# A change to a kernel

A Trainium2 kernel in Tile. Each change is traced through the code before it is run; then its result is given, and at the end why.

## The inputs

From the reference program:

~~~python
D_MODEL = 1024
BATCH = 1
SEQ = 256
DEPTH = 1
GRID_W = 64
CTX_LEN = 256
EPS = 1e-6
GLA_HEADS = 4
GLA_DK = 64
GLA_DV = 128
GLA_RANK = 16
GLA_TAU = 16.0
GLA_CHUNK = 64
GLA_QK_W = GLA_HEADS * GLA_DK
GLA_V_W = GLA_HEADS * GLA_DV
MLA_HEADS = 8
MLA_Q_RANK = 256
MLA_KV_RANK = 128
MLA_NOPE = 64
MLA_ROPE = 32
MLA_V = 64
MLA_QK = MLA_NOPE + MLA_ROPE
MLA_SCALE = MLA_QK ** -0.5
ROPE_BASE = 10000.0
Q_BLOCK = 128
N_EXPERTS = 32
TOP_K = 4
D_FF = 1024
SWIGLU_LIMIT = 7.0
SWIGLU_ALPHA = 1.702
IN_SPLITS = (GLA_QK_W, GLA_QK_W, GLA_V_W, GLA_V_W, GLA_RANK, GLA_RANK,
             MLA_Q_RANK, MLA_KV_RANK, MLA_ROPE, D_MODEL, D_MODEL)
D_IN = sum(IN_SPLITS)
kernel_name = "hybrid_gla_mla_moe_diffusion_block"
~~~

The reference program's inputs, by name, type and shape:

~~~text
x: float32 [1, 256, 1024]
c: float32 [1, 1024]
ctx: float32 [1, 256, 1024]
c_ctx: float32 [1024]
w_mod: float32 [1, 1024, 6144]
b_mod: float32 [1, 6144]
g_pre_mix: float32 [1, 1024]
g_post_mix: float32 [1, 1024]
g_pre_ffn: float32 [1, 1024]
g_post_ffn: float32 [1, 1024]
w_in: float32 [1, 1024, 4032]
gla_w_a2_f: float32 [1, 16, 256]
gla_b_a_f: float32 [1, 256]
gla_w_a2_b: float32 [1, 16, 256]
gla_b_a_b: float32 [1, 256]
gla_g_norm: float32 [1, 128]
mla_g_q: float32 [1, 256]
mla_w_uq: float32 [1, 256, 768]
mla_g_kv: float32 [1, 128]
mla_w_uk: float32 [1, 128, 512]
mla_w_uv: float32 [1, 128, 512]
w_br_gla: float32 [1, 512, 1024]
w_br_mla: float32 [1, 512, 1024]
w_out: float32 [1, 1024, 1024]
router_w: float32 [1, 1024, 32]
router_b: float32 [1, 32]
w_gate: float32 [1, 32, 1024, 1024]
b_gate: float32 [1, 32, 1024]
w_up: float32 [1, 32, 1024, 1024]
b_up: float32 [1, 32, 1024]
w_down: float32 [1, 32, 1024, 1024]
b_down: float32 [1, 32, 1024]
~~~

## The kernel

This version passes the check below. Parts that the changes do not touch are left out, as marked.

~~~python
from contextlib import ExitStack
import concourse.bass as bass
import concourse.tile as tile
from concourse import mybir
from concourse.bass import ds, ts
from concourse._compat import with_exitstack
F32 = mybir.dt.float32
F32R = mybir.dt.float32r
BF16 = mybir.dt.bfloat16
I32 = mybir.dt.int32
U32 = mybir.dt.uint32
AF = mybir.ActivationFunctionType
ALU = mybir.AluOpType
PSUM = bass.MemoryType.PSUM
D = 1024
EPS = 1e-6
NE = 32
SLOTS = 64
MORE = 32
EB = 2
# ... lines 21 to 30 left out
def _cols(table):
    at, n = {}, 0
    for name, w in table:
        at[name] = (n, w)
# ... lines 35 to 40 left out
class Ring:
    def __init__(self, nc, sources, follow=None):
        self.nc, self.sources, self.follow = nc, sources, follow
        self.pools, self.slots = [], 0
        self.loaded, self.issued, self.taken, self.freed = {}, 0, 0, 0
        self.order, self.last = [], None
    def add(self, pool, tag, bufs, times=1):
        self.order += [(pool, tag, bufs)] * times
        self.slots = len(self.order)
    def pump(self, most=None):
        last = min(len(self.sources), self.freed + self.slots, self.issued + (most or len(self.sources)))
        while self.issued < last:
            i = self.issued
            pool, tag, bufs = self.order[i % self.slots]
            shape, src = self.sources[i]
# ... lines 56 to 64 left out
    def take(self):
        v = self.loaded.pop(self.taken)
        self.taken += 1
        return v
# ... lines 69 to 71 left out
class Slots:
    def __init__(self, nc, pool, plan):
        self.nc, self.pool, self.plan = nc, pool, list(plan)
        self.views, self.slot, self.last = {}, {}, {}
        self.busy = set()
    def pump(self, most=None):
        left = []
        waiting = set(self.busy)
        for name, tag, shape, src in self.plan:
            if tag in waiting or most == 0:
                waiting.add(tag)
# ... lines 83 to 86 left out
            waiting.add(tag)
# ... lines 88 to 94 left out
    def take(self, name):
        return self.views.pop(name)
# ... lines 97 to 100 left out
def block_kernel(ctx: ExitStack, tc: tile.TileContext, a, out):
# ... lines 102 to 107 left out
    const = ctx.enter_context(tc.tile_pool(name="const", bufs=1))
    ring_z = ctx.enter_context(tc.tile_pool(name="ring_z", bufs=1))
    ring_a = ctx.enter_context(tc.tile_pool(name="ring_a", bufs=1))
# ... lines 111 to 138 left out
    ring = Slots(nc, ring_a, [(n, "wa" + t, *loads[n]) for n, t in plan])
    def follow(ins, prev):
        if prev is not None:
            tc.add_manual_dep(ins.ins, prev.ins.name,
                              mybir.DependencyInfo(mybir.DependencyClass.NoSync, mybir.DependencyReason.DATA),
                              reason="in the order of use")
    src = []
    for e in range(NE):
        for n in ("w_gate", "w_up", "w_down"):
            for c in range(2):
# ... lines 149 to 151 left out
                elif e == NE - 1 and n == "w_up":
                    shape, w = rows_of(a[n][e], c)
# ... lines 154 to 157 left out
    def ahead(pool, tag, dma):
        moe.add(pool, tag, 1)
        moe.last = dma
# ... lines 161 to 166 left out
    def mm(o, l, r, start, stop):
        nc.tensor.matmul(o, l, r, start=start, stop=stop)
# ... lines 169 to 177 left out
    def zbank(name, shape=(128, 512)):
        return psz.tile(list(shape), F32, tag="z", bufs=4, name=name)
    def bank(name, shape=(128, 512)):
        return ps.tile(list(shape), F32, tag="b", bufs=3, name=name)
    def mbank(name, shape=(128, 512)):
        return ps.tile(list(shape), F32, tag="m", bufs=1, name=name)
    ws_cm, wsp = pool("ws")
    pre_cm, pre = pool("pre")
    def C(name):
        if name in CST:
            o, w = CST[name]
            return cst[:, o:o + w]
        o, w = TAB[name]
        return tab[:, o:o + w]
    def ptile(name, shape, dt=F32):
        return pre.tile(shape, dt, tag=name, name=name)
# ... lines 194 to 212 left out
    hs = [[p.tile([128, 8, 256], F32R, tag=f"h{i}" + t, name=f"h{i}" + t) for t in "hl"] for i, p in enumerate((hxp, pre))]
# ... lines 214 to 247 left out
    one = const.tile([128, 32], F32, name="one")
    nc.vector.memset(one, 1.0)
    sums = ring_z.tile([128, 4096], F32, tag="wz0", name="sums")
    low = sums[:, 2048:].rearrange("p (i s n) -> p i s n", i=2, s=2)
    sums = dict(f=sums[:, :2048], g=sums[:, 2048:])
    def mod_part(name, jj, done=True):
        c, acc, first = int(name[1]), sums[name[0]], name[1] == "0" and jj == 0
# ... lines 255 to 257 left out
        for n in range(2):
            v, to = w[:, ts(n, 1024)], acc[:, ts(n, 1024)]
# ... lines 260 to 272 left out
        for jj in range(4):
            nc.tensor.transpose(pt[:, jj], ms[:, ts(jj, 128)], C("ident"))
# ... lines 275 to 286 left out
    def split(src, p, tag, bufs=2, w=1024, eng=None):
        shape = list(src.shape)
# ... lines 289 to 291 left out
        hi, lo = (p.tile([128, w], F32R, tag=tag + t, bufs=bufs, name=tag + t)[:, :n] for t in "hl")
        if len(shape) == 3:
            hi = hi.rearrange("p (a b) -> p a b", a=shape[1])
            lo = lo.rearrange("p (a b) -> p a b", a=shape[1])
# ... lines 296 to 300 left out
        for _ in range(n):
# ... lines 302 to 325 left out
        for half in range(2):
# ... lines 327 to 337 left out
    def modulated(k):
# ... lines 339 to 345 left out
        for i in range(2):
            hi, lo = (v[:, k] for v in hs[i])
            nc.vector.tensor_sub(lo, t[:, i], hi.bitcast(F32))
    for s in range(4):
# ... lines 350 to 352 left out
        for g in range(2):
            p = bank(f"pht{s}{g}", (128, 4, 128))
            for k in range(4):
                nc.tensor.transpose(p[:, k], xt[s][:, ts(4 * g + k, 128)], C("ident"))
            to = xnT(s // 2, 4 * g, 4)[:, :, ts(s % 2, 128)]
# ... lines 358 to 360 left out
    def weights(k):
        if k % 2 == 0:
            parts[k // 2] = [wsp.tile([128, 2, 512], F32R, tag="ws" + t, bufs=2, name="ws" + t) for t in "hl"]
        hi, lo = (t[:, k % 2] for t in parts[k // 2])
        nc.scalar.copy(hi, w0[:, k])
        yield
        nc.vector.tensor_sub(lo, w0[:, k], hi.bitcast(F32))
        yield
# ... lines 369 to 427 left out
    for _ in z:
# ... lines 429 to 479 left out
    def cols_steps(w, c, outs, eng=None):
        hi, lo = split(w[:, :, ts(c, 128)], wsp, "ws", eng=eng)
# ... lines 482 to 487 left out
        for _ in cols_steps(w, c, outs):
            pass
    def tok_steps(w, c0, n, outs, j0, step, per_bank=1):
        hi, lo = split(w[:, j0:j0 + step, c0:c0 + n], wsp, "ws")
        yield
        for jj in range(step):
# ... lines 494 to 501 left out
    def work():
# ... lines 503 to 515 left out
        w2 = ring.take("p2")
# ... lines 517 to 606 left out
            nc.tensor.transpose(p[:, k], pe[:, ts(k, 128)], C("ident"))
# ... lines 608 to 629 left out
                nc.tensor.transpose(p[:, k, ts(s, 128)], zk[:, s, ts(k, 128)], C("ident"))
# ... lines 631 to 653 left out
        nc.scalar.activation(pe, p, AF.Exp, bias=mx[:, 0:1], accum_out=mx[:, 1:2])
# ... lines 655 to 681 left out
        for d, jj in ((0, 0), (1, 1)):
# ... lines 683 to 698 left out
    sel = const.tile([128, 32], BF16, name="selb")
# ... lines 700 to 702 left out
    bias = sums["f"].rearrange("p (a b) -> p a b", a=2)
# ... lines 704 to 722 left out
        for _ in range(n):
# ... lines 724 to 728 left out
        for _ in range(pool):
# ... lines 730 to 761 left out
    def decays(t):
        p = bank(f"p_cum{t}", (128, 2, 2, 128))
        for d in range(2):
            for pr in range(2):
                mm(p[:, d, pr], la[:, t, 256 * d + 128 * pr:256 * d + 128 * pr + 128],
                   C("cumb" if d else "cumf"), True, True)
# ... lines 768 to 770 left out
        nc.scalar.activation(e2, p, AF.Exp, scale=-1.0)
        p = bank(f"p_rev{t}", (128, 2, 256))
        for d in range(2):
            mm(p[:, d], C("revb" if d else "revf"), la[:, t, 256 * d:256 * d + 256], True, True)
# ... lines 775 to 778 left out
        for c in range(2):
            r = slice(64 * c, 64 * c + 64)
            nc.vector.tensor_mul(kx[t][c][r], er[r], zk[r, t:t + 1].to_broadcast([64, 2, 256]))
        return e1, e2
    ee = [decays(0)]
    Q(1, "g1:0")
    ee.append(decays(1))
# ... lines 786 to 788 left out
    Q(1, "g1:1")
    def states(i):
        ps_ = []
        for d in range(2):
# ... lines 793 to 795 left out
            ps_.append((p, c))
        for d, (p, c) in enumerate(ps_):
            last = 64 * (c % 2) + (63 if d == 0 else 0)
            for pr in range(2):
                nc.vector.scalar_tensor_tensor(st[:, c + 1 - 2 * d, d, pr], st[:, c, d, pr],
                                               ee[c // 2][0][:, d, pr, last:last + 1], p[:, d, pr],
                                               op0=ALU.mult, op1=ALU.add)
    def queries(t):
        for d in range(2):
            for i in range(2):
                r = slice(64 * i, 64 * i + 64)
# ... lines 807 to 817 left out
    pos, ats, ons, ros = {}, {}, {}, {}
    def scores(t, d):
        if d == 0:
            pos[t] = bank(f"po{t}", (128, 4, 128))
        for pr in range(2):
            p = bank(f"p_at{t}{d}{pr}", (128, 2, 128))
            mm(p, ee[t][1][:, d, pr], qx[d][:, pr].rearrange("p a b -> p (a b)"), True, True)
            at = ats[pr] = gla.tile([128, 2, 128], F32, tag="at", bufs=2, name=f"at{t}{d}{pr}")
            m = C("cumb" if d else "cumf")
            nc.vector.scalar_tensor_tensor(at, p, 16.0, m.unsqueeze(1).to_broadcast([128, 2, 128]),
                                           op0=ALU.mult, op1=ALU.mult)
    def inner(t, d):
        for pr in range(2):
            for i in range(2):
                hd = 2 * pr + i
                mm(pos[t][:, hd], ats[pr][:, i], gv[:, t, ts(hd, 128)], d == 0 and hd == 0, False)
    def outer(t):
        po = pos[t]
# ... lines 836 to 842 left out
    def norm(t):
# ... lines 844 to 846 left out
        for hd in range(4):
            nc.scalar.activation(ons[t][:, hd], pos[t][:, hd], AF.Square, accum_out=so[:, hd:hd + 1])
        rstd(ros[t], so, 128)
    def normed_o(t):
        nc.vector.tensor_mul(ons[t], pos[t], ros[t].unsqueeze(2).to_broadcast([128, 4, 128]))
    def outputs(t):
        p = bank(f"p_og{t}", (128, 4, 128))
        for hd in range(4):
            nc.tensor.transpose(p[:, hd], ons[t][:, hd], C("ident"))
        o32 = gla.tile([128, 4, 128], F32, tag="er", bufs=2, name=f"o32{t}")
        def store():
            nc.vector.scalar_tensor_tensor(o32, p, P("gnorm"), sg[:, :, ts(t, 128)], op0=ALU.mult, op1=ALU.mult)
            nc.scalar.copy(og[0][:, :, ts(t, 128)], o32)
            nc.vector.tensor_sub(og[1][:, :, ts(t, 128)], o32, og[0][:, :, ts(t, 128)].bitcast(F32))
        later.append(store)
# ... lines 862 to 869 left out
    Q(1, "g2:0")
    norm(0)
    scores(1, 0)
    Q(1, "g2:1")
# ... lines 874 to 887 left out
    nc.vector.tensor_scalar(ltb, C("revbc"), 16.0, None, op0=ALU.mult)
    nc.vector.memset(oneb, 1.0)
    nc.vector.tensor_copy(sel, C("sel"))
    Q(1, pool=2)
    ring.done("g2")
    fA, fB = mods
    p = zbank("p_rc")[:, :32]
    for j in range(8):
        mm(p, fB[:, 0, j:j + 1].to_broadcast([128, 128]), rw[:, j], j == 0, j == 7)
    Q(1, pool=2)
    nc.vector.tensor_add(rb, rb, p)
    nc.vector.tensor_mul(rw, rw, fA[:, 0].unsqueeze(2).to_broadcast([128, 8, 32]))
# ... lines 900 to 906 left out
    ahead(ring_b, "wb0", None)
# ... lines 908 to 910 left out
    for _ in pool_steps:
        pass
    ahead(ring_b, "wb1", None)
    ring.done("g3")
# ... lines 915 to 920 left out
    def row_all(dst, k, mk):
        for n in range(2):
            p = mk("p_row")
            g = 32 * (2 * k + n)
            mm(p, C("ident")[:, g:g + 1].to_broadcast([128, 128]), rows, True, True)
            nc.scalar.copy(dst[:, ts(n, 512)], p)
    late = ctx.enter_context(tc.tile_pool(name="late", bufs=1, side="right", reuse_waits="tile"))
    op_cm, opl = pool("outp", side="right", reuse_waits="tile")
    bd = late.tile([128, D], F32, name="bd")
    nc.sync.dma_start(bd[:32], a["b_down"])
    x1 = late.tile([128, 2, D], F32, name="x1")
    for t in range(2):
        nc.sync.dma_start(x1[:, t], a["x"][ts(t, 128)])
    gta = opl.tile([128, D], F32, name="gta")
    meh = opl.tile([128, 8, 256], F32R, name="meh")
    mel = opl.tile([128, 8, 256], F32R, name="mel")
    for b, o, name in ((1, om, "w_br_mla"), (0, og, "w_br_gla")):
        w = w_br.pop(name, None) or ring.take(name)
        for c in range(4):
            hi, lo = w_br.pop(4 * (1 - b) + c, None) or split(w[:, :, ts(c, 256)], wsp, "ws")
            p = zbank(f"p_br{c}{b}", (128, 2, 256))
            for i in range(2):
                for k in range(4):
                    mm3(p[:, i], (hi[:, k, ts(i, 128)], lo[:, k, ts(i, 128)]),
# ... lines 945 to 947 left out
            with tc.issue_after(last_e.ins):
                nc.scalar.activation(v, v, AF.Sigmoid)
            nc.vector.tensor_mul(v, v, p)
            if b == 0:
                nc.vector.tensor_add(v, v, zm[1][:, 2 * c:2 * c + 2])
                nc.scalar.copy(meh[:, 2 * c:2 * c + 2], v)
                nc.vector.tensor_sub(mel[:, 2 * c:2 * c + 2], v, meh[:, 2 * c:2 * c + 2].bitcast(F32))
        ring.done(name)
        if b:
            ahead(ring_b, "wb2", None)
            ahead(ring_z, "wz0", None)
    row_all(gta, 0, mbank)
    comb = late.tile([128, 2, 32], F32, name="comb")
    maskb = late.tile([128, 2, 32], BF16, name="maskb")
    posm = late.tile([128, 2, 32], F32, name="posm")
    mx = late.tile([128, 2, 8], F32, name="mx")
    ix = late.tile([128, 2, 8], U32, name="ix")
    ixf = late.tile([128, 2, 4], F32, name="ixf")
    iota = C("iota")
    sx = late.tile([128, 8], F32, name="sx")
    rx = late.tile([128, 8], F32, name="rx")
    r2 = [late.tile([128, 1], F32, name=f"r2_{t}") for t in range(2)]
    zero = late.tile([128, 1], BF16, name="zero")
    nc.vector.memset(zero, 0.0)
    eq = [late.tile([128, 32, 4], F32, name=f"eq{t}") for t in range(2)]
    sm = [late.tile([128, 8], F32, name=f"sm{t}") for t in range(2)]
    def softmax(t, step):
        v = sm[t]
        if step == 0:
            nc.vector.tensor_scalar(v[:, 4:5], mx[:, t, 0:1], -1.0, None, op0=ALU.mult)
            nc.scalar.activation(v[:, 0:4], mx[:, t, 0:4], AF.Exp, bias=v[:, 4:5], accum_out=v[:, 5:6])
        else:
            nc.vector.reciprocal(v[:, 6:7], v[:, 5:6])
            nc.vector.tensor_scalar(v[:, 0:4], v[:, 0:4], v[:, 6:7], None, op0=ALU.mult)
            nc.vector.tensor_mul(eq[t], eq[t], v[:, 0:4].unsqueeze(1).to_broadcast([128, 32, 4]))
            nc.vector.tensor_reduce(comb[:, t], eq[t], axis=mybir.AxisListType.X, op=ALU.add)
    wo = [ring.take("wo0"), ring.take("wo1")]
    pos = [[zbank(f"p_out{t}{n}") for n in range(2)] for t in range(2)]
# ... lines 986 to 988 left out
    def part(k):
        if k not in parts:
            src = wo[k // 4][:, k % 4]
            if k in (4, 5):
                hi, lo = (pre.tile([128, 1024], F32R, tag=("om", "og")[k - 4] + n, name=f"wo{k}{n}") for n in "hl")
                nc.scalar.copy(hi, src)
                nc.vector.tensor_sub(lo, src, hi.bitcast(F32))
                parts[k] = hi, lo
            else:
                parts[k] = split(src, wsp, "ws")
        return parts[k]
    def out_mm(k, t, n):
        hi, lo = part(k)
        mm3(pos[t][n], (meh[:, k, ts(t, 128)], mel[:, k, ts(t, 128)]), (hi[:, ts(n, 512)], lo[:, ts(n, 512)]),
            k == 0, k == 7)
    def rstd2(dst, h):
        nc.vector.tensor_scalar(dst, h[:, 0:1], h[:, 1:2], EPS, op0=ALU.add, op1=ALU.add)
        nc.gpsimd.tensor_tensor(dst, dst, C("nhalf")[:, :1], op=ALU.pow)
    vs, hTs = {}, {}
    def normed(t, n):
        if n == 0:
            vs[t] = opl.tile([128, D], F32, tag="v", bufs=2, name=f"v{t}")
        v = vs[t]
        nc.scalar.activation(v[:, ts(n, 512)], pos[t][n], AF.Square, scale=D ** -0.5, accum_out=sx[:, 2 * t + n:2 * t + n + 1])
        if n == 1:
            rstd2(rx[:, t:t + 1], sx[:, 2 * t:2 * t + 2])
        nc.vector.tensor_mul(v[:, ts(n, 512)], pos[t][n], gta[:, ts(n, 512)])
    def residual(t):
        v = vs[t]
        for n in range(2):
            nc.vector.scalar_tensor_tensor(x1[:, t, ts(n, 512)], v[:, ts(n, 512)], rx[:, t:t + 1], x1[:, t, ts(n, 512)],
                                           op0=ALU.mult, op1=ALU.add)
    def turned(t):
        hT = hTs[t] = opl.tile([128, 8, 128], F32, tag="hT", bufs=2, name=f"h2T{t}")
        ps_ = [bank(f"p_h2T{t}{g}", (128, 4, 128)) for g in range(2)]
        for g in range(2):
            for k in range(4):
                nc.tensor.transpose(ps_[g][:, k], x1[:, t, ts(4 * g + k, 128)], C("ident"))
        nc.scalar.copy(hT[:, :4], ps_[0])
        (nc.vector.tensor_copy if t else nc.scalar.copy)(hT[:, 4:], ps_[1])
    def square(t, g):
        nc.scalar.activation(vs[t][:, ts(g, 512)], x1[:, t, ts(g, 512)], AF.Square, scale=D ** -0.5,
# ... lines 1031 to 1036 left out
    lgs = [late.tile([128, 32], F32, name=f"lg{t}") for t in range(2)]
    def best(t, p):
        lg = lgs[t]
        nc.vector.scalar_tensor_tensor(lg, p, r2[t], rb, op0=ALU.mult, op1=ALU.add)
        nc.vector.max(mx[:, t], lg)
        nc.vector.max_index(ix[:, t], mx[:, t], lg)
        nc.vector.tensor_scalar(ixf[:, t], ix[:, t, :4], 1.0, None, op0=ALU.add)
    def choose(t):
        nc.vector.tensor_tensor(eq[t], iota[:, :32].unsqueeze(2).to_broadcast([128, 32, 4]),
                                ixf[:, t].unsqueeze(1).to_broadcast([128, 32, 4]), op=ALU.is_equal)
        with nc.allow_low_precision(reason="0 or 1"):
            nc.vector.tensor_reduce(maskb[:, t], eq[t], axis=mybir.AxisListType.X, op=ALU.add)
# ... lines 1049 to 1051 left out
    def warm(n):
        for _ in range(n):
            mm(pw, zero.to_broadcast([128, 128]), zero.to_broadcast([128, 512]), True, True)
# ... lines 1055 to 1057 left out
                out_mm(k, t, n)
    for n in range(2):
        for k in range(4, 8):
            out_mm(k, 0, n)
        normed(0, n)
    residual(0)
    for k in range(4, 8):
        out_mm(k, 1, 0)
    normed(1, 0)
    turned(0)
    square(0, 0)
    for k in range(4, 8):
        out_mm(k, 1, 1)
    normed(1, 1)
    square(0, 1)
    rstd2(r2[0], sx[:, 4:6])
    p0 = logits(0)
    warm(5)
    residual(1)
    best(0, p0)
    square(1, 0)
    turned(1)
    square(1, 1)
    rstd2(r2[1], sx[:, 6:8])
    p1 = logits(1)
    choose(0)
    softmax(0, 0)
    best(1, p1)
    choose(1)
    softmax(1, 0)
    close(psz_cm)
    pa_cm, psa = pool("ps_acc", space=PSUM, reuse_waits="tile")
    acc = [[psa.tile([128, 512], F32, tag=f"acc{t}{n}", name=f"acc{t}{n}") for n in range(2)] for t in range(2)]
    for t in range(2):
        for n in range(2):
            mm(acc[t][n], zero.to_broadcast([128, 128]), zero.to_broadcast([128, 512]), True, False)
    warm(4)
    p = bank("p_pos", (128, 3, 32))
    mm(p[:, 0], ltb, maskb[:, 0], True, True)
    mm(p[:, 1], ltb, maskb[:, 1], True, False)
    mm(p[:, 1], oneb, maskb[:, 0], False, True)
    mm(p[:, 2], oneb, maskb[:, 0], True, False)
# ... lines 1100 to 1106 stand in the diff
    def bankb(name, shape=(128, 512), tag="b"):
        return psb.tile(list(shape), F32, tag=tag, bufs=2, name=name)
    close(op_cm)
    close(pre_cm)
    close(ws_cm)
    rings = {"a": ring_a}
    for n in "cde":
        rings[n] = ctx.enter_context(tc.tile_pool(name="ring_" + n, bufs=1, reuse_waits="tile"))
    mo = ctx.enter_context(tc.tile_pool(name="moe", bufs=1, side="right", reuse_waits="tile"))
    for t in RING_E.split():
        moe.add(rings[t[0]], "w" + t, 1)
# ... lines 1118 to 1145 stand in the diff
        nc.vector.tensor_copy(xg[1], p[:, 256:])
        yield
        for n in range(2):
            p = bankb(f"p_xT{n}", (128, 2, 128))
            for b in range(2):
                nc.tensor.transpose(p[:, b], xg[n][:, ts(b, 128)], C("ident"))
            for b in range(2):
                for h in range(2):
                    j = 4 * h + 2 * n + b
                    to, src = X[:, j, ds(SLOTS * i, SLOTS)], p[:, b, ts(h, SLOTS)]
                    if b:
                        nc.scalar.activation(to, src, AF.Identity, bias=fB[:, 0, j:j + 1], scale=fA[:, 0, j:j + 1])
# ... lines 1158 to 1197 stand in the diff
        p = bankb("p_xT", (128, 2, rep, MORE))
        for b in range(2):
            nc.tensor.transpose(p[:, b], xg[:, ts(b, 128)], C("ident"))
        X = mo.tile([128, 8, MORE], F32, tag="X" + tag, name="X")
        Xv = X.rearrange("p (q b) s -> p b q s", b=2)
# ... lines 1203 to 1262 stand in the diff
        nt = slots // 16
        p = bankb("p_aT", (128, nt, 128), tag="b" if tag else "g")
        for k in range(nt):
            nc.tensor.transpose(p[:, k], u[:, ts(k, 128)], C("ident"))
# ... lines 1267 to 1295 stand in the diff
    first = gather_one(X, G, 0)
    next(first)
    tf = late.tile([1, 32, 6], F32, name="tf")
# ... lines 1299 to 1376 stand in the diff
            nc.vector.tensor_copy(cbT[:32], p[:32])
            for t in range(2):
                for n in range(2):
# ... lines 1380 to 1407 stand in the diff
    def finish(t, n):
        o, x, r = v[t][:, ts(n, 512)], x1[:, t, ts(n, 512)], rx[:, 4 * t:4 * t + 1]
        if t or n:
            nc.vector.scalar_tensor_tensor(o, o, r, x, op0=ALU.mult, op1=ALU.add)
        else:
            nc.gpsimd.tensor_add(o, o, x)
        nc.sync.dma_start(out[ts(t, 128), ts(n, 512)], o)
    def scaled(t, n):
        nc.vector.tensor_mul(v[t][:, ts(n, 512)], acc[t][n], gtf[:, ts(n, 512)])
    for n in range(2):
        for t in range(2):
            q, r = sx[:, 4 * t:4 * t + 2], rx[:, 4 * t:4 * t + 1]
            jx = mo.tile([128, 512], F32, tag="s" if n else "g", name=f"jf{t}{n}")
            nc.scalar.activation(jx, acc[t][n], AF.Square, accum_out=q[:, n:n + 1])
            if n:
                nc.vector.tensor_add(r, q[:, 0:1], q[:, 1:2])
                rstd(r, r, D)
            if not (n and t):
                scaled(t, n)
    nc.scalar.activation(v[0][:, :512], v[0][:, :512], AF.Identity, scale=rx[:, 0:1])
    finish(0, 1)
    scaled(1, 1)
    finish(0, 0)
    for n in range(2):
        finish(1, n)
    tc_out.__exit__(None, None, None)
    close(pb_cm)
    close(pa_cm)
def _constants():
    import numpy as np
    f = np.float32
    n = 128
    u, t = np.arange(n)[:, None], np.arange(n)[None, :]
    same = (u // 64) == (t // 64)
    c = {}
    c["ident"] = np.eye(n)
    c["cumf"] = (same & (u <= t)) / 16.0
    c["cumb"] = (same & (u >= t)) / 16.0
    c["revf"] = (same & (u > t)) / 16.0
    c["revb"] = (same & (u < t)) / 16.0
    c["revfc"] = (u > t) / 16.0
    c["revbc"] = (u < t) / 16.0
    c["ones"] = np.full((n, n), 1 / 16.0)
    c["iota"] = np.broadcast_to(np.arange(1, 97), (n, 96))
    sel = np.zeros((n, 32))
    for k in range(96):
        sel[k, k % 32] = 1
    c["sel"] = sel
    c["sel2"] = np.stack([np.arange(n) % 32 == k for k in range(2)], axis=1)
    c["nhalf"] = np.full((n, 8), -0.5)
    c["bounds"] = np.broadcast_to(np.arange(SLOTS, 256, MORE) + 0.5, (n, 6))
# ... lines 1459 to 1461 left out
    for ch in range(32):
        pos = (tok // 64 if ch < 16 else tok % 64).astype(f)
        ang[ch] = pos * inv[ch % 8]
# ... lines 1465 to 1487 left out
    return [np.concatenate([np.asarray(c[k], f).reshape(n, -1) for k, _ in t], axis=1) for t in (_CST, _TAB)]
SWAP = [ch + 8 if ch % 16 < 8 else ch - 8 for ch in range(32)]
def _layout(i):
# ... lines 1491 to 1498 left out
    d["cc"] = np.stack([g["c"][0].reshape(128, 8), g["c_ctx"].reshape(128, 8)], axis=-1)
# ... lines 1500 to 1502 left out
    d["pc"] = np.concatenate([col(v) for v in (g["g_pre_mix"][0], m[0], m[1], g["g_pre_ffn"][0], m[3], m[4],
                                               g["mla_g_q"][0], g["mla_g_kv"][0], g["gla_g_norm"][0])], axis=1)
# ... lines 1505 to 1509 left out
    p0 = np.concatenate([w[:, 1536:1568], zero, kr, kr, w[:, 1824:1952], w[:, 1568:1824]], axis=1)
# ... lines 1511 to 1521 left out
    q = np.concatenate([nope, rope, sw], axis=-1)
    q[:, 1::2] = np.concatenate([rope, sw, nope], axis=-1)[:, 1::2]
    d["w_uq"] = q.reshape(2, 128, 4, 256).transpose(2, 1, 0, 3)
    d["w_uk"], d["w_uv"] = g["mla_w_uk"][0], g["mla_w_uv"][0]
    for n in ("w_br_gla", "w_br_mla", "w_out", "w_gate", "w_up", "w_down", "b_down"):
# ... lines 1527 to 1531 left out
def kernel(**inputs):
# ... lines 1533 to 1536 left out
    a = {n: nc.dram_tensor(f"in_{n}_dram", v.shape, mybir.dt.from_np(v.dtype), kind="ExternalInput").ap()
# ... lines 1538 to 1543 left out
~~~

## The check

Each version is built for the chip and then run in the instruction-level simulator with its race detector on. The run must end, and the outputs must be finite and agree with the reference within bounds. A version can fail by a data race, a semaphore race, a deadlock, NaN or inf, wrong values, a read of memory that it has not written, or a refusal by the build. The simulator fills memory that was never written with NaN and refuses most reads of bytes that still belong to an earlier tile. Tile gives a tile its slot at its first write; tiles of one tag take their slots in the order in which the code first writes them, while other ready work may be reordered; a deadlock over slots is found when the kernel is built. The race detector takes semaphore waits and drains, with what follows from them, as order. Queue order serves between TensorE's matmuls and transposes, except in the row-tile case below; on another engine it does not order a compute instruction's write after an earlier compute instruction's read, whatever the distance. It also counts as data races, when nothing orders them, two engines on one PSUM bank and 32-partition quadrant, reads included; two matmuls from different row tiles of one tiling mode into one bank and quadrant; and two Pool instructions in which different Q7 cores both read or both write the same 16 partitions, the cores being counted from each operand's start partition. A wait on an engine's compute instruction covers its earlier compute instructions. Most reads of SBUF or PSUM bytes last written under another tensor's name are refused, padding included.

## Change 1, to the kernel above

~~~diff
--- before.py
+++ after.py
@@ -1100,7 +1100,7 @@
     mm(p[:, 2], oneb, maskb[:, 1], False, True)
     nc.vector.scalar_tensor_tensor(posm, p[:, 0:2], 1.0, maskb, op0=ALU.add, op1=ALU.mult)
     count = late.tile([1, 32], F32, name="count")
-    trips = late.tile([1, 32], I32, name="trips")
+    trips = late.tile([1, 40], I32, name="trips")
     nc.scalar.copy(count, p[0:1, 2])
     close(ps_cm)
     pb_cm, psb = pool("ps_moe", space=PSUM, side="right", reuse_waits="tile")
@@ -1118,28 +1118,28 @@
     ring = moe
     ring.pump()
     loaded = ring.last
+    def slot_ids(at, slots):
+        return iota[:, at:at + slots].unsqueeze(1).to_broadcast([128, 128 // slots, slots])
     def select(G, i, e):
         for t in range(2):
-            nc.vector.tensor_scalar(G[:, t, i], iota[:, :SLOTS], posm[:, t, e:e + 1], r2[t], op0=ALU.is_equal, op1=ALU.mult)
-    def gather(X, G, i, ne):
-        c = slice(SLOTS * i, SLOTS * (i + ne))
-        for g in range(2):
-            p = bankb("p_xg", (128, 4, SLOTS * ne))
-            for k in range(4):
-                for t in range(2):
-                    mm(p[:, k], x1[:, t, ts(4 * g + k, 128)], G[:, t, i:i + ne].rearrange("p a b -> p (a b)"), t == 0, t == 1)
-            for k in range(4):
-                j = 4 * g + k
-                if k % 2:
-                    nc.scalar.activation(X[:, j, c], p[:, k], AF.Identity, bias=fB[:, 0, j:j + 1], scale=fA[:, 0, j:j + 1])
-                else:
-                    nc.vector.tensor_scalar(X[:, j, c], p[:, k], fA[:, 0, j:j + 1], fB[:, 0, j:j + 1],
-                                            op0=ALU.mult, op1=ALU.add)
+            nc.vector.tensor_scalar(G[:, t, i], slot_ids(0, SLOTS), posm[:, t, e:e + 1], r2[t], op0=ALU.is_equal, op1=ALU.mult)
+    def gather(X, G, g):
+        p = bankb("p_xg", (128, 4, SLOTS * EB))
+        for k in range(4):
+            for t in range(2):
+                mm(p[:, k], x1[:, t, ts(4 * g + k, 128)], G[:, t, :, 0], t == 0, t == 1)
+        for k in range(4):
+            j = 4 * g + k
+            if k % 2:
+                nc.scalar.activation(X[:, j], p[:, k], AF.Identity, bias=fB[:, 0, j:j + 1], scale=fA[:, 0, j:j + 1])
+            else:
+                nc.vector.tensor_scalar(X[:, j], p[:, k], fA[:, 0, j:j + 1], fB[:, 0, j:j + 1],
+                                        op0=ALU.mult, op1=ALU.add)
     def gather_one(X, G, i):
         p = bankb("p_xg")
         for t in range(2):
             for q in range(2):
-                mm(p[SLOTS * q:SLOTS * q + SLOTS], G[:, t, i], x1[:, t, ts(q, 512)], t == 0, t == 1)
+                mm(p[SLOTS * q:SLOTS * q + SLOTS], G[:, t, i, 0], x1[:, t, ts(q, 512)], t == 0, t == 1)
         yield
         xg = [mo.tile([128, 512], F32, tag=n, name="xg")[:, :256] for n in "su"]
         nc.scalar.copy(xg[0], p[:, :256])
@@ -1158,40 +1158,37 @@
                     else:
                         nc.vector.tensor_scalar(to, src, fA[:, 0, j:j + 1], fB[:, 0, j:j + 1], op0=ALU.mult, op1=ALU.add)
         yield
-    def weights(es):
-        n = SLOTS + MORE
-        W = mo.tile([128, 2, EB, n], F32, tag="W", name="W")
-        for t in range(2):
-            for i, e in enumerate(es):
-                nc.vector.tensor_scalar(W[:, t, i], iota, posm[:, t, e:e + 1], comb[:, t, e:e + 1],
-                                        op0=ALU.is_equal, op1=ALU.mult)
-        p = bankb("p_sw", (128, EB, 2, 128))
+    def flat2(v):
+        return v.rearrange("p a b -> p (a b)")
+    def slot_weights(G, es):
+        p = bankb("p_wt", (128, EB))
+        for i, e in enumerate(es):
+            for t in range(2):
+                mm(p[:, i:i + 1], flat2(G[:, t, i]), combr[:, t, e:e + 1], t == 0, t == 1)
+        wt = mo.tile([128, EB], F32, tag="wt", bufs=2, name="wt")
+        nc.vector.tensor_copy(wt, p)
+        return wt
+    def slot_tokens(G):
+        p = bankb("p_st", (128, EB, 2, 128))
         for i in range(EB):
             for t in range(2):
-                nc.tensor.transpose(p[:n, i, t], W[:, t, i], C("ident"))
-        S = mo.tile([128, EB, 2, 128], F32, tag="S", bufs=2, name="S")
-        nc.scalar.copy(S[:n], p[:n])
+                mm(p[:, i, t], flat2(G[:, t, i]), C("ident"), True, True)
+        S = mo.tile([128, EB, 2, 128], F32R, tag="S", bufs=2, name="S")
+        nc.vector.tensor_scalar(S, p, 0.0, None, op0=ALU.is_gt)
         return S
     def block_tiles():
-        return (mo.tile([128, 2, EB, SLOTS], F32, tag="G", name="G"),
+        return (mo.tile([128, 2, EB, 128 // SLOTS, SLOTS], F32, tag="G", name="G"),
                 mo.tile([128, 8, EB * SLOTS], F32, tag="X", bufs=2, name="X"))
-    def prepare(es):
-        G, X = block_tiles()
-        for i, e in enumerate(es):
-            select(G, i, e)
-        gather(X, G, 0, EB)
-        return X, weights(es)
-    def more_gather(e, at, tag="1", pos=None):
+    def more_gather(at, posm, tag="1"):
         rep = 128 // MORE
-        G = mo.tile([128, 2, MORE], F32, tag="G" + tag, name="G")
+        G = mo.tile([128, 2, rep, MORE], F32, tag="G" + tag, name="G")
         for t in range(2):
-            at_ = posm[:, t, e:e + 1] if pos is None else pos[:, t]
-            nc.vector.tensor_scalar(G[:, t], iota[:, at:at + MORE], at_, r2[t], op0=ALU.is_equal, op1=ALU.mult)
+            nc.vector.tensor_scalar(G[:, t], slot_ids(at, MORE), posm[:, t], r2[t], op0=ALU.is_equal, op1=ALU.mult)
         yield None
         p = bankb("p_xg", (128, D // rep))
         for t in range(2):
             for q in range(rep):
-                mm(p[MORE * q:MORE * q + MORE], G[:, t], x1[:, t, ts(q, D // rep)], t == 0, t == 1)
+                mm(p[MORE * q:MORE * q + MORE], G[:, t, 0], x1[:, t, ts(q, D // rep)], t == 0, t == 1)
         xg = mo.tile([128, 512], F32, tag="s", name="xg")[:, :D // rep]
         nc.vector.tensor_copy(xg, p)
         yield None
@@ -1203,60 +1200,51 @@
         A, B = (m[:, 0].rearrange("p (q b) -> p b q", b=2).unsqueeze(3).to_broadcast([128, 2, rep, MORE]) for m in (fA, fB))
         nc.vector.tensor_mul(Xv, p, A)
         nc.vector.tensor_add(Xv, Xv, B)
-        yield X
-    def more_weights(e, at, pos):
-        W = mo.tile([128, 2, MORE], F32, tag="W2", name="W")
+        yield G, X
+    def more_weights(G, comb):
+        p = bankb("p_w1", (128, 1))
         for t in range(2):
-            nc.vector.tensor_scalar(W[:, t], iota[:, at:at + MORE], pos[:, t], comb[:, t, e:e + 1],
-                                    op0=ALU.is_equal, op1=ALU.mult)
-        p = bankb("p_sw", (128, 2, 128))
+            mm(p, flat2(G[:, t]), comb[:, t], t == 0, t == 1)
+        w = mo.tile([128, 1], F32, tag="w1", name="w1")
+        nc.vector.tensor_copy(w, p)
+        return w
+    def more_tokens(G):
+        p = bankb("p_s1", (128, 2, 128))
         for t in range(2):
-            nc.tensor.transpose(p[:MORE, t], W[:, t], C("ident"))
-        S = mo.tile([128, 2, 128], F32, tag="S2", name="S")
-        nc.scalar.copy(S[:MORE], p[:MORE])
-        return S[:MORE]
-    def project(k, p, e, X, o, W, slots, steps=None):
+            mm(p[:, t], flat2(G[:, t]), C("ident"), True, True)
+        S = mo.tile([128, 2, 128], F32, tag="S1", name="S1")
+        nc.vector.tensor_scalar(S, p, 0.0, None, op0=ALU.is_gt)
+        return S
+    def project(k, p, of, X, o, W, slots, steps=None):
         ng = 128 // slots
         width = D // ng
         for h in range(ng):
-            mm(p[slots * h:slots * h + slots], sel[:, e:e + 1].to_broadcast([128, slots]),
+            mm(p[slots * h:slots * h + slots], of.to_broadcast([128, slots]),
                RB[:, k, ts(h, width)], True, False)
-        for c in range(2):
-            for jj in range(4):
-                if steps and 4 * c + jj in (3, 6):
-                    steps.append(next(steps[0]))
-                for h in range(ng):
-                    mm(p[slots * h:slots * h + slots], X[:, 4 * c + jj, ds(o, slots)],
-                       W[2 * k + c][:, jj, ts(h, width)], False, c == 1 and jj == 3)
-    def gated(pg, g):
+        for j in range(8):
+            if steps and j in (3, 6):
+                steps.append(next(steps[0]))
+            w = W(2 * k + j // 4, j % 4)
+            for h in range(ng):
+                mm(p[slots * h:slots * h + slots], X[:, j, ds(o, slots)], w[:, ts(h, width)], False, j == 7)
+    def gated(pg, g, w):
         s = mo.tile([128, 512], F32, tag="s", name="s")[:, :g.shape[1]]
         nc.vector.tensor_scalar(g, pg, LIMIT, None, op0=ALU.min)
         nc.scalar.activation(s, g, AF.Sigmoid, scale=ALPHA)
-        nc.vector.tensor_mul(g, g, s)
+        nc.vector.scalar_tensor_tensor(g, g, w, s, op0=ALU.mult, op1=ALU.mult)
     def upped(pu, g, u):
         nc.vector.tensor_scalar(u, pu, LIMIT, -LIMIT, op0=ALU.min, op1=ALU.max)
         nc.vector.scalar_tensor_tensor(u, u, 1.0, g, op0=ALU.add, op1=ALU.mult)
-    def main_gate(e, X, o, W, steps=None):
-        p = bankb("p_gate", tag="g")
-        project(0, p, e, X, o, W, SLOTS, steps)
-        g = mo.tile([128, 512], F32, tag="g", name="g")
-        gated(p, g)
+    def more_gate(of, X, W, w):
+        p = bankb("p_g1", (128, 256))
+        project(0, p, of, X, 0, W, MORE)
+        g = mo.tile([128, 256], F32, tag="g1", name="g1")
+        gated(p, g, w)
         return g
-    def main_up(e, X, o, W, g):
-        p = bankb("p_up", tag="g")
-        project(1, p, e, X, o, W, SLOTS)
-        u = mo.tile([128, 512], F32, tag="u", name="u")
-        upped(p, g, u)
-        return u
-    def more_gate(e, X, W, g):
-        p = bankb("p_g1", (128, 256))
-        project(0, p, e, X, 0, W, MORE)
-        gated(p, g)
-        return g
-    def more_up(e, X, W, g, tag="1"):
+    def more_up(of, X, W, g):
         p = bankb("p_u1", (128, 256))
-        project(1, p, e, X, 0, W, MORE)
-        u = mo.tile([128, 256], F32, tag="u" + tag, name="u1")
+        project(1, p, of, X, 0, W, MORE)
+        u = mo.tile([128, 256], F32, tag="u1", name="u1")
         upped(p, g, u)
         return u
     def turn(u, slots, tag=""):
@@ -1267,29 +1255,65 @@
         aT = mo.tile([128, nt, 128], F32, tag="aT" + tag, name="aT")
         nc.scalar.copy(aT, p)
         return aT
-    def down(aT, W, slots, y, at=0, half=None, c=None):
+    def down(aT, w_of):
+        p = bankb("p_y", tag="g")
+        for k in range(8):
+            for h in range(2):
+                mm(p[SLOTS * h:SLOTS * h + SLOTS], aT[:, k % 4, ts(k // 4, SLOTS)], w_of(k)[:, ts(h, 512)], k == 0, k == 7)
+        return p
+    def down_parts(aT, w_of, slots, name, tag):
         ng = 128 // slots
         nt = slots // 16
-        w = (D if c is None else 512) // ng
-        p = [bankb("p_y", (128, w), tag="g" if slots == SLOTS else "b")] * ng
-        if c is not None and slots == SLOTS:
-            p[1] = bankb("p_y1", (128, w))
+        p = bankb(name, tag=tag)
         for k in range(8):
-            if half and k == 4:
-                next(half)
-            Wk = W[4 + k // 4][:, k % 4] if c is None else W[4 + c][:, k]
-            for h in range(ng):
-                mm(p[h][slots * h:slots * h + slots], aT[:, k % nt, ts(k // nt, slots)], Wk[:, ts(h, w)], k == 0, k == 7)
-        for h in range(ng):
-            to, src = y[at:at + slots, ds((c or 0) * 512 + w * h, w)], p[h][slots * h:slots * h + slots]
-            if h % 2:
-                nc.vector.tensor_copy(to, src)
-            else:
-                nc.scalar.copy(to, src)
-    def scatter(S, y, last, tokens=(0, 1), halves=(0, 1)):
-        for t in tokens:
-            for n in halves:
-                mm(acc[t][n], S[:, t], y[:, ts(n, 512)], False, last)
+            r = slots * (k % ng)
+            mm(p[r:r + slots], aT[:, k % nt, ts(k // nt, slots)], w_of(k), k < ng, k >= 8 - ng)
+        return p
+    def halves(p):
+        hi, lo = (mo.tile([128, 512], F32R, tag="y" + n, name="y" + n) for n in "hl")
+        nc.scalar.copy(hi, p)
+        nc.vector.tensor_sub(lo, p, hi.bitcast(F32))
+        return hi, lo
+    def scatter(S, ys):
+        for t in range(2):
+            for y in ys:
+                for h in range(2):
+                    r = slice(SLOTS * h, SLOTS * h + SLOTS)
+                    mm(acc[t][h], S[r, t], y[r], False, False)
+    def scatter_parts(S, ys, n, last=False):
+        for t in range(2):
+            for y in ys:
+                mm(acc[t][n], S[:, t], y, False, last and y is ys[-1])
+    def more_down(S, aT, w_of, n):
+        p = down_parts(aT, w_of, MORE, f"p_y1{n}", "b")
+        y = mo.tile([128, 512], F32, tag="y1", name="y1")
+        nc.scalar.copy(y, p)
+        scatter_parts(S, [y], n)
+    def crowded():
+        with tc.If(worst > 1):
+            with tc.For_i(0, NE, 1) as ev:
+                one_e = ds(ev, 1)
+                rv = nc.values_load(trips[:1, one_e], min_val=0, max_val=(256 - SLOTS) // MORE)
+                pe = mo.tile([128, 2, 1], F32, tag="pe", name="pe")
+                ce = mo.tile([128, 2, 1], F32, tag="ce", name="ce")
+                se = mo.tile([128, 1], BF16, tag="se", name="se")
+                nc.vector.tensor_scalar(pe, posm[:, :, one_e], -float(SLOTS), None, op0=ALU.add)
+                nc.vector.tensor_copy(ce, combr[:, :, one_e])
+                nc.vector.tensor_copy(se, sel[:, one_e])
+                with tc.For_i(1, rv, 1):
+                    def rows_from(w, r):
+                        t = mo.tile([128, D], F32, tag="wx", name="wx")
+                        nc.sync.dma_start(t, a[w].rearrange("e (k p) n -> k p e n", p=128)[r][:, one_e].rearrange("p e n -> p (e n)"))
+                        return t
+                    nc.vector.tensor_scalar(pe, pe, -float(MORE), None, op0=ALU.add)
+                    G2, X2 = list(more_gather(0, pe))[-1]
+                    w2 = more_weights(G2, ce)
+                    def of(c, j):
+                        return rows_from(("w_gate", "w_up")[c // 2], 4 * (c % 2) + j)
+                    u2 = more_up(se, X2, of, more_gate(se, X2, of, w2))
+                    S2, a2T = more_tokens(G2), turn(u2, MORE, "1")
+                    for n in range(2):
+                        more_down(S2, a2T, lambda k: rows_from("w_down", k)[:, ts(n, 512)], n)
     todo, gtf = None, bd
     G, X = block_tiles()
     select(G, 0, 0)
@@ -1299,78 +1323,83 @@
     nc.vector.tensor_tensor(tf, count.unsqueeze(2).to_broadcast([1, 32, 6]),
                             C("bounds")[:1].unsqueeze(1).to_broadcast([1, 32, 6]), op=ALU.is_gt)
     nc.vector.tensor_reduce(count, tf, axis=mybir.AxisListType.X, op=ALU.add)
-    nc.vector.tensor_copy(trips, count)
-    steps = [more_gather(0, SLOTS)]
+    nc.vector.tensor_copy(trips[:, :32], count)
+    most = late.tile([1, 1], F32, name="most")
+    nc.vector.tensor_reduce(most, count, axis=mybir.AxisListType.X, op=ALU.max)
+    nc.vector.tensor_copy(trips[:, 32:33], most)
+    steps = [more_gather(SLOTS, posm[:, :, 0:1])]
     next(steps[0])
     next(first)
     next(first)
     softmax(0, 1)
     softmax(1, 1)
+    combr = late.tile([128, 2, 32], F32, name="combr")
+    rr = late.tile([128, 2], F32, name="rr")
+    for t in range(2):
+        nc.vector.reciprocal(rr[:, t:t + 1], r2[t])
+        nc.vector.tensor_scalar(combr[:, t], comb[:, t], rr[:, t:t + 1], None, op0=ALU.mult)
+    select(G, 1, 1)
     chain.__exit__(None, None, None)
     ctx.enter_context(tc.manual_schedule(engines={E.PE}))
+    def blocks(e, ins=None):
+        with ExitStack() as es:
+            if ins is not None:
+                es.enter_context(tc.issue_after(ins))
+            return nc.values_load(trips[:1, e:e + 1], min_val=0, max_val=(256 - SLOTS) // MORE)
     for e in range(NE):
         i = e % EB
         if e and i == 0:
-            X, S = batch
-        W = [ring.take() for _ in range(6)]
-        def blocks(ins=None):
-            with ExitStack() as es:
-                if ins is not None:
-                    es.enter_context(tc.issue_after(ins))
-                return nc.values_load(trips[:1, e:e + 1], min_val=0, max_val=(256 - SLOTS) // MORE)
-        ahead, early = e < 1, e < 5
-        rv = blocks(None if e else loaded.ins)
+            X, S, wt = batch
+        Ws = [ring.take() for _ in range(6)]
+        def W(c, j):
+            return Ws[c][:, j]
+        ahead = early = e == 0
+        rv = blocks(e, None if e else loaded.ins)
+        of = sel[:, e:e + 1]
         def more_first():
-            X1 = steps[-1] if ahead else list(more_gather(e, SLOTS))[-1]
-            g1 = mo.tile([128, 2, 128], F32, tag="aT1", name="g1").rearrange("p a b -> p (a b)")
-            return X1, more_gate(e, X1, W, g1)
-        def even_more():
-            with tc.If(rv > 1):
-                pe = mo.tile([128, 2, 1], F32, tag="pe", name="pe")
-                nc.vector.tensor_scalar(pe, posm[:, :, e:e + 1], -float(SLOTS), None, op0=ALU.add)
-                with tc.For_i(1, rv, 1):
-                    nc.vector.tensor_scalar(pe, pe, -float(MORE), None, op0=ALU.add)
-                    X2 = list(more_gather(e, 0, "2", pe))[-1]
-                    S2 = more_weights(e, 0, pe)
-                    g2 = more_gate(e, X2, W, mo.tile([128, 2, 128], F32, tag="aT2", name="g2").rearrange("p a b -> p (a b)"))
-                    aT2 = turn(more_up(e, X2, W, g2, "2"), MORE, "2")
-                    y2 = mo.tile([128, D], F32, tag="y2", name="y2")[:MORE]
-                    for c in (0, 1) if e == NE - 1 else (None,):
-                        down(aT2, W, MORE, y2, c=c)
-                    scatter(S2, y2, False)
-        g = main_gate(e, X, SLOTS * i, W, steps if ahead else None)
+            G1, X1 = steps[-1] if ahead else list(more_gather(SLOTS, posm[:, :, e:e + 1]))[-1]
+            return G1, X1, more_gate(of, X1, W, more_weights(G1, combr[:, :, e:e + 1]))
+        p = bankb("p_gate", tag="g")
+        project(0, p, of, X, SLOTS * i, W, SLOTS, steps if ahead else None)
+        if e == 0:
+            wt = slot_weights(G, [0, 1])
+        g = mo.tile([128, 512], F32, tag="g", name="g")
+        gated(p, g, wt[:, i:i + 1])
         if early:
             with tc.If(rv > 0):
-                X1, g1 = more_first()
-            even_more()
+                G1, X1, g1 = more_first()
             ring.done(2)
-            rv = blocks(ring.last.ins)
-        if e == NE - 1:
-            scatter(*todo, False, [0])
-        u = main_up(e, X, SLOTS * i, W, g)
+            rv = blocks(e, ring.last.ins)
+        p = bankb("p_up", tag="g")
+        project(1, p, of, X, SLOTS * i, W, SLOTS)
+        u = mo.tile([128, 512], F32, tag="u", name="u")
+        upped(p, g, u)
         with tc.If(rv > 0):
             if not early:
-                X1, g1 = more_first()
-            u1 = more_up(e, X1, W, g1)
-        if not early:
-            even_more()
+                G1, X1, g1 = more_first()
+            u1 = more_up(of, X1, W, g1)
         ring.done(2 if early else 4)
-        y = mo.tile([128, D], F32, tag="y", name="y")
-        nc.gpsimd.memset(y[SLOTS:SLOTS + MORE], 0.0)
-        for t in range(2):
-            if 0 < e < NE - 1 or t and e:
-                scatter(*todo, False, [t])
-            if t == (e == NE - 1):
-                aT = turn(u, SLOTS)
-        nxt = None
+        if e:
+            scatter(*todo)
+        following = list(range(e - i + EB, e - i + 2 * EB))
+        if e and following[0] < NE:
+            if i == 0 or e == 1:
+                Gn, Xn = block_tiles()
+                for k, f in enumerate(following):
+                    select(Gn, k, f)
+                gather(Xn, Gn, 0)
+            if i == 1:
+                gather(Xn, Gn, 1)
+        aT = turn(u, SLOTS)
         if e == 0:
-            S = weights([0, 1])
-            select(G, 1, 1)
+            S = slot_tokens(G)
             nxt = gather_one(X, G, 1)
-            next(nxt)
-            next(nxt)
+            for _ in range(3):
+                next(nxt)
+        if i == 1 and following[0] < NE:
+            batch = Xn, slot_tokens(Gn), slot_weights(Gn, following)
         if e == 9:
-            cbT = mo.tile([128, 2, 128], F32, tag="aT2", name="cbT")
+            cbT = mo.tile([128, 2, 128], F32, tag="aT1", name="cbT")
             p = bankb("p_cbT", (128, 2, 128))
             for t in range(2):
                 nc.tensor.transpose(p[:32, t], comb[:, t], C("ident"))
@@ -1380,28 +1409,28 @@
                     mm(acc[t][n], cbT[:32, t], bd[:32, ts(n, 512)], False, False)
         if e == 11:
             row_all(gtf, 1, bankb)
-        if e == 1 or e > 1 and i == 0 and e + EB < NE:
-            batch = prepare(list(range(e - i + EB, e - i + 2 * EB)))
-        todo = (S[:SLOTS + MORE, i], y[:SLOTS + MORE])
-        def more_down(c):
-            down(a1T, W, MORE, y, SLOTS, c=c)
+        def w_of(k, n):
+            if e == NE - 1:
+                return Ws[4 + n][:, k]
+            return Ws[4 + k // 4][:, k % 4, ts(n, 512)]
         if e < NE - 1:
-            down(aT, W, SLOTS, y, half=nxt)
+            todo = S[:, i], halves(down(aT, lambda k: Ws[4 + k // 4][:, k % 4]))
             with tc.If(rv > 0):
-                a1T = turn(u1, MORE, "1")
-                more_down(None)
+                S1, a1T = more_tokens(G1), turn(u1, MORE, "1")
+                for n in range(2):
+                    more_down(S1, a1T, lambda k: w_of(k, n), n)
         else:
-            def first_half():
-                yield scatter(*todo, True, halves=[0])
-            down(aT, W, SLOTS, y, c=0)
-            with tc.If(rv > 0):
-                a1T = turn(u1, MORE, "1")
-                more_down(0)
-            down(aT, W, SLOTS, y, c=1, half=first_half())
-            with tc.If(rv > 0):
-                more_down(1)
-            scatter(*todo, True, halves=[1])
+            for n in range(2):
+                ys = halves(down_parts(aT, lambda k: w_of(k, n), SLOTS, f"p_y{n}", "g"))
+                with tc.If(rv > 0):
+                    if n == 0:
+                        S1, a1T = more_tokens(G1), turn(u1, MORE, "1")
+                    more_down(S1, a1T, lambda k: w_of(k, n), n)
+                scatter_parts(S[:, i], ys, n, True)
         ring.done(2)
+        if e == 2:
+            worst = nc.values_load(trips[:1, 32:33], min_val=0, max_val=(256 - SLOTS) // MORE)
+            crowded()
     v = [mo.tile([128, D], F32, tag="X", bufs=2, name=f"v{t}") for t in range(2)]
     tc_out = tc.manual_schedule(engines={E.DVE, E.Activation, E.Pool})
     tc_out.__enter__()
~~~

### Trace

1. The hunks in order.
- `trips` grows to [1, 40] I32.
- `slot_ids`, `select`: `G` gains a repeat axis; `gather` takes one half `g` and feeds `G[:, t, :, 0]` as the moving operand into `p_xg` (tag "b").
- `gather_one` takes `G[:, t, i, 0]` as stationary.
- `weights` and `prepare` go. `slot_weights` (`p_wt`, `wt`) and `slot_tokens` (`p_st`, `S` now F32R) come. `G1` becomes [128, 2, 4, 32].
- `more_weights`, `more_tokens` use matmuls; `project` takes `of` and a function `W`; `gated` multiplies by `w`; new tag "g1".
- `down` writes one bank; new `down_parts`, `halves` (tags "yh", "yl", F32R), `scatter` on row slices into `acc[t][h]`, `scatter_parts`, `more_down` ("y1"), `crowded` (nested `For_i`, tags "wx", "ce", "se").
- New `most`, `combr`, `rr`; `select(G, 1, 1)` moves up; the expert loop is reordered; `cbT` moves to tag "aT1".
- `w_of`; `todo` holds the halves; `crowded()` runs at e == 2.

2. First reads of new names. `trips[:, :32]` and `trips[:, 32:33]` are written before `blocks` and the load of `worst`; columns 33 to 39 are never read. `combr` is written after `softmax(1, 1)` and first read in `slot_weights` at e == 0. `wt` is set at e == 0 before `gated`. `S` is set by `slot_tokens(G)` before `todo` is formed. Each has its writer ahead of its reader.

3. Shapes. `slot_ids(0, 64)` is [128, 2, 64], equal to `G[:, t, i]`. `flat2(G[:, t, i])` is [128, 128], so `p_wt` gets 128 partitions with the slot weight repeated in both halves, which matches the two column halves of `g`. The value is r2 times comb/r2, that is comb. `p_st` is 2·2·128 = 512 fp32, one bank; `is_gt 0` turns r2 into 1. `p_xg` is 4·128 = 512 fp32. `G[:, t, :, 0]` is [128, 2, 64] with an element step of 128 inside the partition, 128 columns in all.

4. Do accumulation groups share a bank wrongly? The Trainium skill, "PSUM — Partial Sum Buffer", says a start clears the bits of the bank on the quadrants written, not the data. In `slot_weights` column 0 closes at t = 1 before column 1 starts. In `down`, k = 0 starts h = 0 on partitions 0–63 and h = 1 on 64–127: separate quadrants. In `down_parts` with 32 slots, k = 0..3 start at r = 0, 32, 64, 96 and k = 4..7 add and stop; with 64 slots k = 0, 1 start and k = 6, 7 stop. The partial sums over k are joined by the 128-row contraction in `scatter_parts`, where `S` repeats the slots. The arithmetic holds.

5. The batch hand-over. e = 0: `if e and` skips; `gather_one(X, G, 1)` runs all three yields. e = 1: following = [2, 3]; `block_tiles`, both gathers, then `batch`. e = 2: `X` = slot 1 of tag "X"; `Xn` takes slot 0, last read by `project(1, ...)` at e = 1. e = 3: `gather(Xn, Gn, 1)` fills columns 4..7 before `batch`. e = 30: following[0] = 32, nothing is gathered. Tag "G" has one slot; the old `G` is last read by `slot_tokens` one expert earlier than the next `select`. For "S" with two slots, the new `S` at e = 3 replaces the one last read by the scatter at e = 2. No cycle over slots appears here.

6. `scatter`, run by hand at e = 1 with `todo = S[:, 0], (hi, lo)`. The line is `mm(acc[t][h], S[r, t], y[r], False, False)`, with h the innermost loop. Issue order for t = 0:
- m1: hi, rows 0–63, into `acc[0][0]`
- m2: hi, rows 64–127, into `acc[0][1]`
- m3: lo, rows 0–63, into `acc[0][0]`
- m4: lo, rows 64–127, into `acc[0][1]`
then the same for t = 1. Each `acc` tile has its own tag, hence its own bank. Row tile 0 always goes to `acc[t][0]`, row tile 64 always to `acc[t][1]`. Do two row tiles of this mode meet in one bank? Within `scatter` they do not.

7. The neighbours on the same banks. At e == 9 `mm(acc[t][n], cbT[:32, t], bd[:32, ...])` uses 32 rows from partition 0, another tiling mode. `scatter_parts` and the zeroing matmuls use 128 rows. The check counts only row tiles of one tiling mode, so `acc[t][1]` seeing row tile 64 in the 64-row mode and row tile 0 in the others is outside that clause. The pairing of `h` with the bank index closes the suspicion.

8. Operand types. `scatter` pairs F32R `S` with F32R halves; `more_down` pairs F32 `S1` with F32 `y`. Writing F32R from `nc.scalar.copy` and `tensor_sub` has the form of `split`; `S` is written by a VectorE `tensor_scalar` from one PSUM input. New is an F32R matmul at row tile 64 with a 128-column output. The same PSUM page notes that float32r matmuls force the full column group; here all 128 output partitions are written. On row tiles with float32r the Trainium skill does not say.

9. Tiles across conditionals. `G1`, `g1`, `u1`, `S1` are written under `tc.If(rv > 0)` and read under a later `If` on the same `trips` entry. At e = 0, `G1` comes from `steps[-1]`, the tuple appended at j = 6. `cbT` takes "aT1" at e = 9; `a1T` of e = 8 was consumed inside its `If`, and the next `turn(u1, ...)` follows the `cbT` matmuls in code order.

10. `crowded` at e == 2. It runs only when some expert holds more than 96 tokens; the build sees it either way. It reuses "G1", "X1", "g1", "u1", "aT1", all last read inside the e = 2 block just above. `pe` = posm − 64 − 32 matches ids 1..32, slots 97 onward. Tag "wx" has one slot: each `W(...)` call allocates a tile, the four matmuls read it, and the next DMA waits for that release. In `project`, c = 2k + j//4 gives rows 4·(c % 2) + j % 4 = 0..7. `sel[:, one_e]` and `combr[:, :, one_e]` are SBUF reads at a register offset into static tiles. `trips[:1, one_e]` is a register-indexed load, and the DMA source carries a register offset on the expert axis; the builder's rules for these are not printed.

11. Space in `mo`, bytes per partition. Added: G +1024, G1 +768, yh and yl 4096, y1 2048, g1 1024, S1 1024, wx 4096, small tiles under 200: about 14,200. Removed: W 1536, y 4096, y2 4096, G2 256, X2 1024, W2 256, S2 1024, aT2 1024, u2 1024: 14,336. The net is close to zero. PSUM keeps tags "b" and "g" at two banks each beside four `acc` banks; `p_y` of e − 1 is drained by `halves` before `p_up` needs its slot.

12. Removed waits. The GpSimd memset of `y` goes with `y`; `halves` writes all 128 partitions of both tiles, so no unwritten rows are read. `stop` falls on the last `lo` matmul of each bank at e = 31, after `more_down` for that n.

13. Weighing. No fault certain on every schedule was found. Possible ones, in order: a refusal of the F32R row-tiled matmul or of the nested dynamic loop with register-indexed operands; then a race report on `acc`. The riskiest new access is the row-tiled write in `scatter`, closed by `mm(acc[t][h], S[r, t], y[r], False, False)`, which binds each row tile to its own bank. The version is expected to pass.

Verdict before the run: it passes the check (chance of passing: 62 in 100).

### Result

The version passed the check. It also gave the right result on a Trainium2 chip.

## Why change 1 passed

A near version failed with a data race:

~~~text
PsumBankConflict: PSUM bank conflict (core 0): PE WRITE(acc00_2845) and the earlier PE WRITE(acc00_2845) both use PSUM bank 0, partitions 0-31, and nothing orders them: the earlier instruction is PE instruction #1884 and engine PE is only synchronized with PE instructions through #1883. PSUM collision: two Tensor Engine matmuls from different row tiles (stationary operands at SBUF partitions 0 and 32, tiling mode 32x128) write the same PSUM bank quadrant (partitions 0-127 and 0-127) without ordering. The PE array runs different row tiles of one tiling mode concurrently; on trn2 this is NRT error 1004 (PSUM_COLLISION) at 4 or more fp32 columns per matmul and silently wrong sums at 1-2 columns [cut]
~~~

From that version to this one:

~~~diff
--- before.py
+++ after.py
@@ -1256,32 +1256,38 @@
         nc.scalar.copy(aT, p)
         return aT
-    def down(aT, w_of, slots, n, name, tag):
+    def down(aT, w_of):
+        p = bankb("p_y", tag="g")
+        for k in range(8):
+            for h in range(2):
+                mm(p[SLOTS * h:SLOTS * h + SLOTS], aT[:, k % 4, ts(k // 4, SLOTS)], w_of(k)[:, ts(h, 512)], k == 0, k == 7)
+        return p
+    def down_parts(aT, w_of, slots, name, tag):
         ng = 128 // slots
         nt = slots // 16
-        w = n // ng
-        p = bankb(name, (128, w), tag=tag)
+        p = bankb(name, tag=tag)
         for k in range(8):
-            Wk = w_of(k)
-            for h in range(ng):
-                mm(p[slots * h:slots * h + slots], aT[:, k % nt, ts(k // nt, slots)], Wk[:, ts(h, w)], k == 0, k == 7)
+            r = slots * (k % ng)
+            mm(p[r:r + slots], aT[:, k % nt, ts(k // nt, slots)], w_of(k), k < ng, k >= 8 - ng)
         return p
-    def scatter(S, ys, slots, n, at=0, last=False, tokens=(0, 1)):
-        ng = 128 // slots
-        w = n // ng
-        for t in tokens:
-            for k, y in enumerate(ys):
-                for h in range(ng):
-                    r, c = slice(slots * h, slots * h + slots), at + w * h
-                    mm(acc[t][c // 512][:, ds(c % 512, w)], S[r, t], y[r], False, last and k == len(ys) - 1)
-    def halves(p, c=0):
-        hi, lo = (mo.tile([128, 512], F32R, tag="y" + n, name="y" + n)[:, ds(256 * c, p.shape[1])] for n in "hl")
+    def halves(p):
+        hi, lo = (mo.tile([128, 512], F32R, tag="y" + n, name="y" + n) for n in "hl")
         nc.scalar.copy(hi, p)
         nc.vector.tensor_sub(lo, p, hi.bitcast(F32))
         return hi, lo
-    def more_down(S, aT, w_of, n, at, last=False):
-        p = down(aT, w_of, MORE, n, "p_y1", "b")
-        y = mo.tile([128, 256], F32, tag="y1", name="y1")[:, :p.shape[1]]
+    def scatter(S, ys):
+        for t in range(2):
+            for y in ys:
+                for h in range(2):
+                    r = slice(SLOTS * h, SLOTS * h + SLOTS)
+                    mm(acc[t][h], S[r, t], y[r], False, False)
+    def scatter_parts(S, ys, n, last=False):
+        for t in range(2):
+            for y in ys:
+                mm(acc[t][n], S[:, t], y, False, last and y is ys[-1])
+    def more_down(S, aT, w_of, n):
+        p = down_parts(aT, w_of, MORE, f"p_y1{n}", "b")
+        y = mo.tile([128, 512], F32, tag="y1", name="y1")
         nc.scalar.copy(y, p)
-        scatter(S, [y], MORE, n, at)
+        scatter_parts(S, [y], n)
     def crowded():
         with tc.If(worst > 1):
@@ -1306,5 +1312,7 @@
                         return rows_from(("w_gate", "w_up")[c // 2], 4 * (c % 2) + j)
                     u2 = more_up(se, X2, of, more_gate(se, X2, of, w2))
-                    more_down(more_tokens(G2), turn(u2, MORE, "1"), lambda k: rows_from("w_down", k), D, 0)
+                    S2, a2T = more_tokens(G2), turn(u2, MORE, "1")
+                    for n in range(2):
+                        more_down(S2, a2T, lambda k: rows_from("w_down", k)[:, ts(n, 512)], n)
     todo, gtf = None, bd
     G, X = block_tiles()
@@ -1402,20 +1410,22 @@
         if e == 11:
             row_all(gtf, 1, bankb)
+        def w_of(k, n):
+            if e == NE - 1:
+                return Ws[4 + n][:, k]
+            return Ws[4 + k // 4][:, k % 4, ts(n, 512)]
         if e < NE - 1:
-            def w_of(k):
-                return Ws[4 + k // 4][:, k % 4]
-            todo = S[:, i], halves(down(aT, w_of, SLOTS, D, "p_y", "g")), SLOTS, D
+            todo = S[:, i], halves(down(aT, lambda k: Ws[4 + k // 4][:, k % 4]))
             with tc.If(rv > 0):
-                more_down(more_tokens(G1), turn(u1, MORE, "1"), w_of, D, 0)
+                S1, a1T = more_tokens(G1), turn(u1, MORE, "1")
+                for n in range(2):
+                    more_down(S1, a1T, lambda k: w_of(k, n), n)
         else:
-            for c in range(2):
-                def w_of(k, c=c):
-                    return Ws[4 + c][:, k]
-                ys = halves(down(aT, w_of, SLOTS, 512, f"p_y{c}", "b" if c else "g"), c)
+            for n in range(2):
+                ys = halves(down_parts(aT, lambda k: w_of(k, n), SLOTS, f"p_y{n}", "g"))
                 with tc.If(rv > 0):
-                    if c == 0:
+                    if n == 0:
                         S1, a1T = more_tokens(G1), turn(u1, MORE, "1")
-                    more_down(S1, a1T, w_of, 512, 512 * c)
-                scatter(S[:, i], ys, SLOTS, 512, 512 * c, True)
+                    more_down(S1, a1T, lambda k: w_of(k, n), n)
+                scatter_parts(S[:, i], ys, n, True)
         ring.done(2)
         if e == 2:
~~~

The weakest place is the set of matmuls that add expert outputs into the four `acc` banks. The deciding rule: two TensorE writes from different row tiles of one tiling mode into one bank and quadrant collide, and queue order does not separate them. The check, the message and the Trainium skill, "PSUM — Partial Sum Buffer", agree on it.

The near version used one `scatter` for both slot counts. Called from `more_down` with `MORE` = 32 and `n` = `D`, it has `ng` = 4 and `w` = 256, so `c` runs 0, 256, 512, 768 and `c // 512` runs 0, 0, 1, 1. Rows 0–31 and rows 32–63 then both write `acc[0][0]`, back to back. The message reports a pair of this shape: `acc00_2845`, stationary operands at partitions 0 and 32, mode 32x128.

In the passing version `more_down` calls `scatter_parts`, whose `mm(acc[t][n], S[:, t], y, ...)` contracts all 128 rows as one tile; `down_parts` lays the partial sums over k on partitions `slots * (k % ng)`, and `S1` repeats the slots four times, so the sum is unchanged. Row slices stay in `scatter` with 64 rows, where `acc[t][h]` gives each row tile its own bank. The kernel before the change scattered 96 rows, or 32 in `even_more`, from partition 0, one row tile per matmul.

The trace in hindsight. Steps 6 and 7 decided it: step 6 bound each 64-row tile to its own bank, and step 7 noted the 128 rows of `scatter_parts`, the line that removes the near version's collision. The counts in steps 3 to 6 and 11 recompute (14,336 removed). Step 5 names a wrong last reader of the old `G`: after `slot_tokens` it is still read by `gather_one(X, G, 1)` at e = 0 and by `slot_weights(Gn, following)` at the later hand-overs. Both are still one expert before the next `select`, so the conclusion stands. Steps 8 and 10 rested on builder behaviour not printed. The pass settles that the build accepts the F32R row-tiled matmul and the nested `For_i` with register-indexed operands, and the chip run gave right values with the F32R scatter. Whether `worst > 1` held is not shown, so the body of `crowded` counts as not run.

To carry over. When a change slices a matmul's contraction rows (`S[r, t]`, `y[r]`), list for each slot count which PSUM bank every row slice writes: two row tiles of one tiling mode must not meet in one bank and quadrant on queue order alone. A mapping that is safe with two 64-row tiles and two banks can collide with four 32-row tiles.
